# A change to a kernel

A Trainium2 kernel in Tile for eight cores. Each change is traced through the code before it is run; then its result is given, and at the end why.

## The inputs

From the reference program:

~~~python
D_MODEL = 1024
BATCH = 1
SEQ = 1024
DEPTH = 1
HEAD_DIM = 64
D_MIX = D_MODEL
DIFF_HEADS = (3 * D_MIX) // (8 * HEAD_DIM)
DIFF_DV = HEAD_DIM
DIFF_DK = HEAD_DIM // 2
DSA_HEADS = (3 * D_MIX) // (8 * HEAD_DIM)
DSA_DH = HEAD_DIM
DSA_LATENT = 2 * HEAD_DIM
N_IDX_HEADS = 8
D_IDX = 64
DSA_TOPK_MAX = 256
RET_HEADS = D_MIX // HEAD_DIM - DIFF_HEADS - DSA_HEADS
RET_DK = HEAD_DIM
RET_DV = HEAD_DIM
RET_CHUNK = 128
Q_BLOCK = 128
ROPE_BASE = 10000.0
NORM_EPS = 1e-6
NEG = -1e30
IDX_SCALE = (N_IDX_HEADS ** -0.5) * (D_IDX ** -0.5)
IN_SIZES = (
    DIFF_HEADS * 2 * DIFF_DK,
    DIFF_HEADS * 2 * DIFF_DK,
    DIFF_HEADS * DIFF_DV,
    DSA_HEADS * DSA_DH,
    DSA_LATENT,
    N_IDX_HEADS * D_IDX,
    D_IDX,
    N_IDX_HEADS,
    RET_HEADS * RET_DK,
    RET_HEADS * RET_DK,
    RET_HEADS * RET_DV,
    D_MIX,
)
IN_COLS = sum(IN_SIZES)
kernel_name = "hymba_style_diff_dsa_retention_trunk"
_drawn_inputs = setup_float32
def setup_float32(seed: int = 0) -> dict:
    key = jax.random.key(0)
    ks = jax.random.split(key, 11)
    f32 = jnp.float32
    x = jax.random.normal(ks[0], (BATCH, SEQ, D_MODEL), f32)
    attn_norm = 1.0 + 0.02 * jax.random.normal(ks[1], (DEPTH, D_MODEL), f32)
    w_in = jax.random.normal(ks[2], (DEPTH, D_MODEL, IN_COLS), f32) * D_MODEL ** -0.5
    diff_lambda = 0.1 * jax.random.normal(ks[3], (DEPTH, 4, DIFF_DK), f32)
    diff_norm = 1.0 + 0.02 * jax.random.normal(ks[4], (DEPTH, DIFF_DV), f32)
    kv_norm = 1.0 + 0.02 * jax.random.normal(ks[5], (DEPTH, DSA_LATENT), f32)
    w_uk = jax.random.normal(ks[6], (DEPTH, DSA_HEADS, DSA_DH, DSA_LATENT), f32) * DSA_LATENT ** -0.5
    w_uv = jax.random.normal(ks[7], (DEPTH, DSA_HEADS, DSA_LATENT, DSA_DH), f32) * DSA_LATENT ** -0.5
    ret_norm = 1.0 + 0.02 * jax.random.normal(ks[8], (DEPTH, RET_DV), f32)
    w_out = jax.random.normal(ks[9], (DEPTH, D_MIX, D_MODEL), f32) * (D_MIX ** -0.5) * (2 * DEPTH) ** -0.5
    final_norm = 1.0 + 0.02 * jax.random.normal(ks[10], (D_MODEL,), f32)
    return {"x": x, "attn_norm": attn_norm, "w_in": w_in, "diff_lambda": diff_lambda,
            "diff_norm": diff_norm, "kv_norm": kv_norm, "w_uk": w_uk, "w_uv": w_uv,
            "ret_norm": ret_norm, "w_out": w_out, "final_norm": final_norm}
def setup_float32(seed=0):
    import zlib
    import numpy as np
    out = dict(_drawn_inputs(seed))
    spreads = {}
    factors = {'attn_norm': 4.254,
     'diff_lambda': 3.831,
     'diff_norm': 8.0,
     'kv_norm': 8.0,
     'ret_norm': 8.0,
     'final_norm': 2.922}
    for name, (base, spread) in spreads.items():
        noise = np.random.default_rng([zlib.crc32(name.encode()), seed]).standard_normal(out[name].shape)
        drawn = base * np.exp(spread * noise) if base else spread * noise
        out[name] = __import__('jax').numpy.asarray(drawn.astype(out[name].dtype))
    for name, factor in factors.items():
        out[name] = (out[name] * factor).astype(out[name].dtype)
    return out
def setup_inputs():
    return {k: jnp.asarray(v).astype(jnp.bfloat16) for k, v in setup_float32(0).items()}
~~~

## The kernel

This version passes the check below. Parts that the changes do not touch are left out, as marked.

~~~python
import math
import ml_dtypes
import numpy as np
import concourse.bass as bass
from concourse import mybir
from concourse.libnrt import PhysicalAddress, get_dma_mask_from_physical, logical_to_physical_core_id
BF = mybir.dt.bfloat16
F32 = mybir.dt.float32
FH = mybir.dt.float16
A = mybir.AluOpType
AF = mybir.ActivationFunctionType
AX = mybir.AxisListType
NB = 16
C_DQ, C_DK, C_DV, C_SQ, C_CKV, C_IQ, C_IK, C_IW = 0, 384, 768, 1152, 1536, 1664, 2176, 2240
C_RQ, C_RK, C_RV, C_G, C_END = 2248, 2504, 2760, 3016, 4040
EPS = 1e-6
NEG = -1e30
def input_shard_spec():
    return {}
def tables():
    S = 1024
    t = np.arange(128)
# ... lines 23 to 44 left out
def kernel(tc, ins, outs):
    nc = tc.nc
    V, S, P, T = nc.vector, nc.scalar, nc.gpsimd, nc.tensor
    ALL = [list(range(8))]
# ... lines 49 to 52 left out
    iot_d = nc.inline_tensor(np.tile(np.arange(8, dtype=np.float32) * 1e30, (128, 1)).astype(np.float32), name="iot")
    import contextlib
    with contextlib.ExitStack() as es:
# ... lines 56 to 58 left out
        ET = mybir.EngineType
        def t_(shape, dt=F32, name=None, tag=None):
            return sb.tile(shape, dt, name=name, tag=tag or name)
        def mm(shape=(128, 512), dt=F32, name="mm"):
            return ps.tile(list(shape), dt, name=name, tag="mm", bufs=2)
        def acc(shape=(128, 512), dt=F32, name="acc"):
            return ps.tile(list(shape), dt, name=name, tag="acc", bufs=2)
        def s2():
            return ps.tile([128, 2, 512], F32, name="s2", tag="s2", bufs=2)
# ... lines 68 to 71 left out
        def wtile(name, c0, c1):
            return t_([128, 8, c1 - c0], BF, name)
        def wload(w, c0, c1, k0, k1):
            ld(out=w[:, k0:k1, :], in_=wv[:, k0:k1, c0:c1])
        def after(w, dep):
            V.tensor_copy(w, dep)
# ... lines 78 to 99 left out
        def bload(off, ap, n):
            ld(out=small[:, off:off + n], in_=ap.partition_broadcast(128))
# ... lines 102 to 111 left out
        wE = wtile("wE", C_SQ, C_CKV)
        wG = wtile("wG", C_G, C_END)
        wO = t_([128, 8, 1024], BF, "wO")
        wuk = t_([128, 3, 128], BF, "wuk")
        wuv = t_([128, 6, 64], BF, "wuv")
        onesb = t_([128, 128], BF, "onesb")
        V.memset(onesb[:], 1.0)
        warm = t_([128, 512], BF, "warm")
        V.memset(warm[:], 0.0)
        S.activation(warm[0:1, 0:1], onesb[0:1, 0:1], AF.Exp)
        wp = acc()
        for _ in range(11):
            T.matmul(wp[:], onesb[:], warm[:], start=True, stop=True)
        eighth = t_([128, 1], FH, "eighth")
        V.memset(eighth[:], 0.125)
# ... lines 127 to 146 left out
        NR = 8
# ... lines 148 to 154 left out
        V.tensor_copy(idb[:], idf[:])
        idh = t_([128, 128], FH, "idh")
        V.tensor_copy(idh[:], idf[:])
        def rstd(out, ssq, scale, n):
            P.tensor_scalar(out, ssq, scale, EPS, A.mult, A.add)
            P.tensor_tensor(out, out, mhalf[:, :n], A.pow)
        gt = mm((128, 8), BF, "gt")
        T.transpose(gt[:], gcol8[:], idb[0:8, 0:8])
        gcol = t_([128, 8], F32, "gcol")
        V.tensor_copy(gcol[:], gt[:])
        xt = mm((128, 8, 128), BF, "xt")
        for k in range(8):
            T.transpose(xt[:, k, :], x_sb[:, k * 128:(k + 1) * 128], idb[:])
        for _ in range(9):
            T.matmul(wp[:], onesb[:], warm[:], start=True, stop=True)
        junk = t_([128, 1024], BF, "junk")
        ssq = t_([128, 1], F32, "ssq")
# ... lines 172 to 182 left out
        for e in range(2):
            q = slice(4 * e, 4 * e + 4)
            V.tensor_tensor(xg[:, q], xt[:, q], gcol[:, q].unsqueeze(2).to_broadcast([128, 4, 128]), A.mult)
            S.copy(xh[:, q], xg[:, q])
        for e in range(2):
            q = slice(4 * e, 4 * e + 4)
            V.tensor_tensor(xl[:, q], xg[:, q], xh[:, q], A.subtract)
        iq_p = mm()
        ik_p = acc()
        def iproj(o, c0, c1, h, ks):
            for k in ks:
                T.matmul(o[:, :c1 - c0], (xh, xl)[h][:, k, :], wA[:, k, c0 - C_CKV:c1 - C_CKV],
                         start=(h == 0 and k == 0), stop=(h == 1 and k == 7))
        iproj(ik_p, C_IK, C_RQ, 0, range(8))
        iproj(iq_p, C_IQ, C_IK, 0, range(4))
        rb = acc()
        T.matmul(rb[:, :128], onesf[:], dg[:], start=True, stop=True)
        iproj(ik_p, C_IK, C_RQ, 1, range(8))
        iproj(iq_p, C_IQ, C_IK, 0, range(4, 8))
# ... lines 202 to 213 left out
        ik_mine = t_([128, 2, 128], BF, "ik_mine")
        S.copy(ik_mine[:], ikt[:])
        n1 = cc1.remote_dma_broadcast_einops(ik_all[:].rearrange("p r a t -> p r (a t)"), ik_mine[:].rearrange("p a t -> p (a t)"),
                                             remote_sem=cc1.sems[0], repeat="R p f -> S p R f")
# ... lines 218 to 232 left out
        iqv = iq_p[:].rearrange("p (h d) -> p h d", h=8)
        S.copy(iqs[:, :, 0, :], iqv)
        after(wD[0:1, 0, 0:1], iqs[0:1, 0, 0, 0:1])
        V.tensor_tensor(iqs[:, :, 1, :], iqv, iqs[:, :, 0, :], A.subtract)
        ck_p = mm()
        for k in range(8):
            T.matmul(ck_p[:, 0:128], uT[:, k, :], wA[:, k, 0:128], start=(k == 0), stop=(k == 7))
# ... lines 240 to 242 left out
        def dk_mm(cks):
            for c, k in cks:
                T.matmul(dk_p[0:96, c * 128:(c + 1) * 128], wB[:, k, c * 96:(c + 1) * 96], uT[:, k, :],
                         start=(k == 0), stop=(k == 7))
# ... lines 247 to 256 left out
        for g in range(2):
            S.copy(iqT[:, 4 * g:4 * g + 4], iqt[:, 4 * g:4 * g + 4])
        V.scalar_tensor_tensor(mV[:, 390:518], ck_p[:, 0:128], crs[:], small[:, 1088:1216], A.mult, A.mult)
        dk_mm(cks[20:])
        S.copy(mT[0:96, 0:4, :], dk_p[0:96, :].rearrange("p (c t) -> p c t", c=4))
        r2, r3 = cc2.sems
        n2_ = cc2.remote_dma_broadcast_einops(aT[:].rearrange("p r a t -> p r (a t)"), mT[:].rearrange("p a t -> p (a t)"),
# ... lines 264 to 268 left out
        def head(h):
# ... lines 270 to 273 left out
            else:
                sps = [mm()[:], mm()[:]]
            for g in range(2):
                T.matmul(sps[g], iqT[:, h, :], ik_all[:, g * 4:g * 4 + 4, 0, :], start=True, stop=False)
                T.matmul(sps[g], iqT[:, h, :], ik_all[:, g * 4:g * 4 + 4, 1, :], start=False, stop=True)
            rl = rls if h == 7 else wk.tile([128, 1024], F32, name="rl")
            if heads[0] % 3:
# ... lines 281 to 286 left out
            else:
                o = sums[h]
                V.scalar_tensor_tensor(o[:], rl[:], sg[:, h:h + 1], fc[:, 0:1024] if h == 0 else o[:], A.mult, A.add)
        def pafter(w, dep):
            P.tensor_copy(w, dep)
# ... lines 292 to 298 left out
        def dq_mm(cks):
            for c, k in cks:
                T.matmul(dq_p[0:96, c * 128:(c + 1) * 128], wD[:, k, c * 96:(c + 1) * 96], uT[:, k, :],
                         start=(k == 0), stop=(k == 7))
# ... lines 303 to 308 left out
        dq_mm(cks[20:])
        dv_p = mm()
        for k in range(8):
            T.matmul(dv_p[:, 0:384], uT[:, k, :], wV[:, k, :], start=(k == 0), stop=(k == 7))
# ... lines 313 to 315 left out
        def reorder(dst, src):
            P.tensor_copy(dst, src.rearrange("p r (j i) -> p j r i", j=8))
# ... lines 318 to 320 left out
        for a in range(3):
            S.mul(qD[a * 32:a * 32 + 32, :, a, :], dq_p[a * 32:a * 32 + 32, :].rearrange("p (c t) -> p c t", c=4), 32 ** -0.5)
        S.copy(mV[:, 0:390].rearrange("p (h e) -> p h e", h=6)[:, :, 0:64], dv_p[:, 0:384].rearrange("p (h e) -> p h e", h=6))
        n3_ = cc2.remote_dma_broadcast_einops(aV[:], mV[:], remote_sem=r3, repeat="R (j i) f -> S (R i) j f",
                                              sizes={"j": 8, "i": NB})
        cc2.wait_inc(r3, n3_, acquire=[aV[:]])
        c2.__exit__(None, None, None)
        aR = t_([128, 8, 2, 128], BF, "aR", "xg")
        aW = t_([128, 8, 256], FH, "aW")
        co3 = tc.collective(replica_groups=ALL, shared_outs=[aR[:], aW[:]], sems=2)
        cc3 = co3.__enter__()
        mx = t_([128, 1], F32, "mx")
        V.tensor_tensor_reduce(score[:], score[:], rls[:], 1.0, -1e37, A.add, A.max, mx[:])
        lo = t_([128, 1], F32, "lo")
        jf = junk
        jb = t_([128, 1024], BF, "jb", "xl")
        V.tensor_tensor_reduce(jf[:], score[:], cbp[:], 1.0, 1e30, A.add, A.min, lo[:])
        pafter(wG[0:1, 0, 0:1], mV[0:1, 0:1])
        pafter(wG[0:1, 0, 512:513], mV[0:1, 0:1])
        pafter(wE[0:1, 0, 0:1], mV[0:1, 0:1])
        for g in range(2):
            ld(out=wG[:, :, 512 * g:512 * g + 512], in_=wv[:, :, C_G + 512 * g:C_G + 512 * g + 512])
        wload(wE, C_SQ, C_CKV, 0, 8)
        ld(out=wuk[:], in_=ins["w_uk"][0].rearrange("(c p) d r -> (p d) c r", p=2))
        ld(out=wuv[:], in_=ins["w_uv"][0].rearrange("h r d -> r h d"))
        def kT(c, j, p1=128):
            if c == 4:
                return cT[:, j, :]
            k, c = (kA, c) if c < 3 else (kA3, 0) if c == 3 else (kR, c - 5)
            return k[0:p1, c, j].rearrange("p r i -> p (r i)")
# ... lines 351 to 355 left out
        P.tensor_single_scalar(nst[:], stp[:], -1.0, A.mult)
        cnt = t_([128, 1], F32, "cnt")
        an = t_([128, 1], F32, "an")
        n2 = t_([128, 1], F32, "n2")
        mm_ = t_([128, 1], F32, "mm_")
        base = t_([128, 2], F32, "base")
        t1 = t_([128, 1], F32, "t1")
        m3 = t_([128, 2], F32, "m3")
        V.tensor_single_scalar(m3[:, 0:1], mx[:], 2.0 / 3, A.mult)
        V.tensor_single_scalar(m3[:, 1:2], mx[:], 1.0 / 3, A.mult)
        V.scalar_tensor_tensor(n2[:], lo[:], -1.0 / 3, m3[:, 0:1], A.mult, A.subtract)
        V.scalar_tensor_tensor(t1[:], lo[:], 2.0 / 3, m3[:, 1:2], A.mult, A.add)
        def probes(r):
            S.activation(jf[:], score[:], AF.Sign, bias=n2[:], accum_out=an[:])
            V.tensor_scalar(jb[:], score[:], t1[:], None, A.is_ge, A.add, accum_out=cnt[:])
            V.scalar_tensor_tensor(base[:, 0:1], stp[:, r:r + 1], -2.0 / 3 if r < NR - 1 else -1.25, t1[:], A.mult, A.add)
            V.scalar_tensor_tensor(base[:, 1:2], stp[:, r:r + 1], 1.0 / 3 if r < NR - 1 else 1.25, t1[:], A.mult, A.subtract)
        def narrow(r):
            V.tensor_single_scalar(an[:], an[:], -512.0, A.is_ge)
            V.scalar_tensor_tensor(mm_[:], cnt[:], 256.0, an[:], A.is_ge, A.add)
            V.scalar_tensor_tensor(n2[:], mm_[:], nst[:, r:r + 1], base[:, 1:2], A.mult, A.add)
            V.scalar_tensor_tensor(t1[:], mm_[:], stp[:, r:r + 1], base[:, 0:1], A.mult, A.add)
        acd = t_([128, 12, 128], BF, "acd")
        def diff_scores(j, pr, p1):
            n = 128 - NB * j
            sp = s2()
            for b in range(2):
                c = 2 * pr + b
                T.matmul(sp[:, b, 0:3 * n], kT(c, j, p1), qD[0:p1, c, :, NB * j:128], start=True, stop=False)
                T.matmul(sp[:, b, 0:3 * n].rearrange("p (a t) -> p a t", a=3)[:, :, 0:NB], bc[:, 0:128],
                         id6[:, 0:3, NB * j:NB * j + NB], start=False, stop=True)
            return sp[:, :, 0:3 * n].rearrange("p b (a t) -> p b a t", a=3)
        def diff_max(j, pr, direct=False):
            sv = diff_scores(j, pr, 96)
            dst = acd[:, 6 * pr:6 * pr + 6, NB * j:128].rearrange("p (b a) t -> p b a t", b=2)
            if j == 0:
                S.copy(dst, sv)
            elif direct:
                todo.append((dst, sv))
            else:
                tv = wk.tile([128, 2, 3, 128 - NB * j], BF, name="tv", bufs=4)
                S.copy(tv[:], sv)
                todo.append((dst, tv[:]))
        todo = []
        def fold():
            dst, tv = todo.pop(0)
            V.tensor_tensor(dst, tv, dst, A.max)
        do = [None, None]
        def diff_exp(j, pr):
            pT = pTs[j % 4]
            if do[pr] is None:
                do[pr] = acc()
            sv = diff_scores(j, pr, 128)
            S.activation(pT[:, 6 * pr:6 * pr + 6, NB * j:128].rearrange("p (b a) t -> p b a t", b=2), sv, AF.Exp)
        def diff_pv(j, pr):
            pT = pTs[j % 4]
            for m in range(6):
                h = 3 * pr + m // 2
                T.matmul(do[pr][:, m * 65:(m + 1) * 65], pT[:, 6 * pr + m, :], aV[:, j, h * 65:h * 65 + 65],
                         start=(j == 7 and m == 0), stop=(j == 0), skip_group_check=True)
        rT = t_([128, 8, 4, 128], BF, "rT", "wC")
        rps = {}
        def ret_mm(j):
            n = 128 - NB * j
            if j:
                P.memset(rT[:, j, :, 0:NB * j], 0.0)
            rp = rps[j] = mm()
            for c in range(2):
                T.matmul(rp[:, c * 2 * n:(c + 1) * 2 * n], kT(5 + c, j), rqB[:, c, :, NB * j:128], start=True, stop=True)
        def ret_ev(j, dve):
            n = 128 - NB * j
            (V.tensor_copy if dve else S.copy)(rT[:, j, :, NB * j:128], rps[j][:, 0:4 * n].rearrange("p (h t) -> p h t", h=4))
            dgv = rT[:, j, :, NB * j:NB * j + NB]
            P.tensor_tensor(dgv, dgv, bc[:, 128:].unsqueeze(1).to_broadcast([128, 4, NB]), A.mult)
        sqT = t_([128, 3, 128], FH, "sqT")
        qlT = t_([128, 6, 128], FH, "qlT")
        cT = t_([128, 8, 128], FH, "cT", "iqs")
        gts = t_([128, 1024], F32, "gts")
        y = t_([128, 1024], FH, "y")
        yT = t_([128, 8, 128], FH, "yT", "iqT")
        gps = [None, None]
        def gate_mm(g, ks=range(8)):
            if ks[0] == 0:
                gps[g] = mm()
            for k in ks:
                T.matmul(gps[g][:], uT[:, k, :], wG[:, k, g * 512:(g + 1) * 512], start=(k == 0), stop=(k == 7))
        def gate_act(g):
            th_ = t_([128, 512], F32, f"th{g}", "jb2" if g else "cbp")
            gv = gts[:, g * 512:(g + 1) * 512]
            S.activation(th_[:], gps[g][:], AF.Tanh, scale=0.5)
            S.copy(gv, gps[g][:])
            P.tensor_tensor(th_[:], th_[:], gv, A.mult)
            P.tensor_tensor(gv, th_[:], gv, A.add)
        def head_norm(o, n, gate, dst, i):
            sq2 = t_([128, n, 64], F32, f"sq2{i}")
            ss = t_([128, n], F32, f"ss{i}")
            P.tensor_tensor(sq2[:], o, o, A.mult)
            def red():
                V.tensor_reduce(ss[:], sq2[:], AX.X, A.add)
            def fin():
                rstd(ss[:], ss[:], 1.0 / 64, n)
                P.tensor_tensor(sq2[:], o, gate, A.mult)
                P.tensor_tensor(dst, sq2[:], ss[:].unsqueeze(2).to_broadcast([128, n, 64]), A.mult)
            return red, fin
        nv = t_([128, 2, 64], F32, "nv")
        lv = small[:, 1280:1408].rearrange("p (a b d) -> p a b d", a=2, b=2)
        lp = t_([128, 2, 32], F32, "lp")
        ls = t_([128, 2], F32, "ls")
        nlam = t_([128, 1], F32, "nlam")
        P.tensor_single_scalar(nv[:, 0, :], small[:, 1024:1088], 0.5 * 0.8, A.mult)
        P.tensor_single_scalar(nv[:, 1, :], small[:, 1216:1280], 0.5, A.mult)
        P.tensor_tensor(lp[:], lv[:, :, 0], lv[:, :, 1], A.mult)
        rqk = t_([128, 8, 2, 32], F32, "rqk")
        cosT = fc[:, 1024:1280].rearrange("p (h d) -> p h d", h=8)
        sinT = fc[:, 1280:1536].rearrange("p (h d) -> p h d", h=8)
        ro = t_([128, 8, 2, 32], BF, "ro")
        rof = ro[:].rearrange("p h a d -> p (h a d)")
        ra = t_([128, 8, 32], F32, "ra")
        rb1 = t_([128, 8, 32], F32, "rb1")
        ra2 = t_([128, 8, 32], F32, "ra2")
        rb2 = t_([128, 8, 32], F32, "rb2")
        def rotate(q):
            P.tensor_tensor(ra[:, q], rqk[:, q, 0], cosT[:, q], A.mult)
            P.tensor_tensor(rb1[:, q], rqk[:, q, 1], sinT[:, q], A.mult)
            P.tensor_tensor(ro[:, q, 0], ra[:, q], rb1[:, q], A.subtract)
            P.tensor_tensor(ra2[:, q], rqk[:, q, 0], sinT[:, q], A.mult)
            P.tensor_tensor(rb2[:, q], rqk[:, q, 1], cosT[:, q], A.mult)
            P.tensor_tensor(ro[:, q, 1], ra2[:, q], rb2[:, q], A.add)
        sqp = [None]
        def sq_mm():
            sq_p = sqp[0] = mm()
            for c in range(3):
                for k in range(8):
                    T.matmul(sq_p[:, c * 128:(c + 1) * 128], wE[:, k, c * 128:(c + 1) * 128], uT[:, k, :],
                             start=(k == 0), stop=(k == 7))
        qlp = []
        def ql_mm():
            for g in range(2):
                ql_p = mm()
                qlp.append(ql_p)
                for m in range(3):
                    h = 2 * m + g
                    p0 = (h % 2) * 64
                    T.matmul(ql_p[:, m * 128:(m + 1) * 128], wuk[p0:p0 + 64, h // 2, :], sqT[p0:p0 + 64, h // 2, :],
                             start=True, stop=True)
        def ql_ev():
            for g in range(2):
                V.tensor_single_scalar(qlT[:, g:6:2, :], qlp[g][:, 0:384].rearrange("p (h t) -> p h t", h=3), 64 ** -0.5, A.mult)
        units = [(j, pr) for j in range(8) for pr in range(2)]
        pos = [0]
        def maxes(n, direct=False):
            for j, pr in units[pos[0]:pos[0] + n]:
                diff_max(j, pr, direct)
            pos[0] += n
        def folds(n):
            for _ in range(n):
                fold()
        eu = [(j, pr) for pr in range(2) for j in range(7, -1, -1)]
        epos = [0, 0]
        def exps(n):
            for _ in range(n):
                if epos[0] < 16:
                    diff_exp(*eu[epos[0]])
                    epos[0] += 1
                while epos[1] < epos[0] - 2:
                    diff_pv(*eu[epos[1]])
                    epos[1] += 1
        def pvs():
            while epos[1] < epos[0]:
                diff_pv(*eu[epos[1]])
                epos[1] += 1
        maxes(4)
        rqk_p = mm()
        for k in range(8):
            T.matmul(rqk_p[:], uT[:, k, :], wC[:, k, 0:512], start=(k == 0), stop=(k == 7))
        probes(0)
        maxes(2, True)
        S.copy(rqk[:], rqk_p[:].rearrange("p (h a d) -> p h a d", h=8, a=2))
        rotate(slice(4, 8))
        folds(4)
        maxes(2)
        rv_p = mm()
        for k in range(8):
            T.matmul(rv_p[:, 0:256], uT[:, k, :], wC[:, k, 512:768], start=(k == 0), stop=(k == 7))
        narrow(0)
        probes(1)
        S.copy(mW[:], rv_p[:, 0:256])
        maxes(2)
        folds(4)
        rt = mm((128, 2, 128), BF, "rt")
        for c in range(2):
            T.transpose(rt[:, c, :], rof[:, 256 + c * 128:384 + c * 128], idb[:])
        S.copy(mR[:], rt[:])
        maxes(2)
        r4, r5 = cc3.sems
        n4 = cc3.remote_dma_broadcast_einops(aR[:].rearrange("p r a t -> p r (a t)"), mR[:].rearrange("p a t -> p (a t)"),
                                             remote_sem=r4, repeat="R p f -> S p R f")
        n5 = cc3.remote_dma_broadcast_einops(aW[:], mW[:], remote_sem=r5, repeat="R (j i) f -> S (R i) j f",
                                             sizes={"j": 8, "i": NB})
        for g in range(2):
            pafter(wO[0:1, 4 * g, 0:1], mR[0:1, 0, 0:1])
            ld(out=wO[:, 4 * g:4 * g + 4, :], in_=wov[:, 4 * g:4 * g + 4, :])
        bload(0, ins["final_norm"][:], 1024)
        rotate(slice(0, 4))
        gate_mm(0)
        narrow(1)
        probes(2)
        maxes(4, True)
        folds(len(todo))
        gate_act(0)
        ct = mm((128, 8, 128), FH, "ct")
        for j in range(8):
            T.transpose(ct[:, j, :], aV[:, j, 390:518], idh[:])
        narrow(2)
        at = ps.tile([128, 12, 128], BF, name="at", tag="s2", bufs=2)
        for m in range(12):
            T.transpose(at[:, m, :], acd[:, m, :], idb[:])
        cc3.wait_inc(r4, n4, acquire=[aR[:]])
        cc3.wait_inc(r5, n5, acquire=[aW[:]])
        co3.__exit__(None, None, None)
        for c in range(2):
            reorder(kR[:, c], aR[:, :, c, :])
        probes(3)
        S.copy(cT[:], ct[:])
        V.tensor_reduce(nmd[:, :, 0:67:33], at[:].rearrange("p (c a) t -> p c a t", c=4), AX.X, A.max, negate=True)
        gate_mm(1)
        rt2 = mm((128, 2, 128), BF, "rt2")
        for c in range(2):
            T.transpose(rt2[:, c, :], rof[:, c * 128:c * 128 + 128], idb[:])
        gate_act(1)
        narrow(3)
        probes(4)
        for pr in range(2):
            np_ = s2()
            for b in range(2):
                c = 2 * pr + b
                for a in range(3):
                    T.matmul(np_[96:128, b, a * 128:(a + 1) * 128], nmd[:, c, a * 32:(a + 1) * 32], idb[:], start=True, stop=True)
            S.copy(qD[96:128, 2 * pr:2 * pr + 2, :, :], np_[96:128, :, 0:384].rearrange("p b (a t) -> p b a t", a=3))
        sq_mm()
        for a in range(2):
            S.copy(rqB[a * 64:a * 64 + 64, :, a, :], rt2[a * 64:a * 64 + 64, :, :])
        V.tensor_reduce(ls[:], lp[:], AX.X, A.add)
        S.activation(ls[:], ls[:], AF.Exp)
        P.tensor_tensor(nlam[:], ls[:, 1:2], ls[:, 0:1], A.subtract)
        P.tensor_single_scalar(nlam[:], nlam[:], -(0.8 - 0.6 * math.exp(0.0)), A.add)
        ga = gts[:, 0:384].rearrange("p (h d) -> p h d", h=6)
        gb = gts[:, 384:768].rearrange("p (h d) -> p h d", h=6)
        gc = gts[:, 768:1024].rearrange("p (h d) -> p h d", h=4)
        P.tensor_tensor(gc, gc, nv[:, 1:2, :].to_broadcast([128, 4, 64]), A.mult)
        P.tensor_tensor(ga, ga, nv[:, 0:1, :].to_broadcast([128, 6, 64]), A.mult)
        narrow(4)
        probes(5)
        S.copy(sqT[:], sqp[0][:, 0:384].rearrange("p (c t) -> p c t", c=3))
        exps(3)
        ql_mm()
        exps(1)
        narrow(5)
        probes(6)
        ql_ev()
        exps(3)
        ret_mm(0)
        ret_mm(1)
        narrow(6)
        probes(7)
        ret_ev(0, True)
        ret_ev(1, True)
        exps(3)
        ret_mm(2)
        ret_mm(3)
        narrow(7)
        lo = t1
        S.activation(jf[:], score[:], AF.Sign, bias=n2[:], accum_out=an[:])
        ret_ev(2, False)
        ret_ev(3, False)
        ret_mm(4)
        ret_mm(5)
        exps(2)
        ret_ev(4, False)
        ret_ev(5, False)
        ret_mm(6)
        ret_mm(7)
        exps(1)
        ret_ev(6, False)
        ret_ev(7, False)
        z = t_([128, 1024], F32, "z", "ik_all")
        V.tensor_scalar(z[:], score[:], lo[:], 3 * NEG, A.is_lt, A.mult)
        V.tensor_tensor(z[:], z[:], score[:], A.subtract)
        e_ = t_([128, 1], F32, "e_")
        V.tensor_scalar(e_[:], an[:], 0.5e30, 256.5e30, A.mult, A.add)
        z8 = t_([128, 8], F32, "z8")
        V.max(z8[:], z[:])
        e2 = t_([128, 1], F32, "e2")
        V.tensor_single_scalar(e2[:], e_[:], 0.5e30, A.max)
        few = t_([128, 1], F32, "few")
        V.tensor_scalar(few[:], e_[:], -0.25e30, -1e29, A.is_lt, A.mult)
        pen = t_([128, 8], F32, "pen")
        V.scalar_tensor_tensor(pen[:], iot[:], e2[:], z8[:], A.subtract, A.max)
        nthr = t_([128, 1], F32, "nthr")
        V.tensor_reduce(nthr[:], pen[:], AX.X, A.min)
        thr = t_([128, 1], F32, "thr")
        V.scalar_tensor_tensor(thr[:], nthr[:], -1.0, few[:], A.mult, A.add)
        maskb = t_([128, 8, 8, NB], BF, "maskb", "rqk")
        for js in (slice(0, 2), slice(2, 8)):
            V.tensor_scalar(maskb[:, js], score[:].rearrange("p (r j i) -> p j r i", r=8, j=8)[:, js], thr[:], NEG, A.is_lt, A.mult)
        exps(1)
        ro_p = mm()
        for j in range(8):
            for h in range(4):
                T.matmul(ro_p[:, h * 64:(h + 1) * 64], rT[:, j, h, :], aW[:, j, h * 64:(h + 1) * 64],
                         start=(j == 0 and h == 0), stop=(j == 7), skip_group_check=True)
        exps(2)
        acs = t_([128, 6, 128], BF, "acs", "acd")
        scA = t_([128, 2496], F32, "scA", "wA")
        scB = t_([128, 960], F32, "scB", "wD")
        sc = []
        o = 0
        for j in range(8):
            if j == 4:
                o = 0
            n = 6 * (128 - NB * j)
            sc.append((scA if j < 4 else scB)[:, o:o + n].rearrange("p (h t) -> p h t", h=6))
            o += n
        def dsa_max(j):
            n = 128 - NB * j
            sp = s2()
            mk = maskb[:, j].rearrange("p r i -> p (r i)")
            for b in range(2):
                o = sp[:, b, 0:3 * n]
                T.matmul(o, kT(4, j), qlT[:, 3 * b:3 * b + 3, NB * j:128], start=True, stop=False)
                T.matmul(o, mk, id6[:, 0:3, NB * j:128], start=False, stop=True)
            sv = sp[:, :, 0:3 * n].rearrange("p b (a t) -> p b a t", a=3)
            S.copy(sc[j].rearrange("p (b a) t -> p b a t", b=2), sv)
            dv = acs[:, :, NB * j:128]
            if j == 0:
                S.copy(acs[:, :, 0:NB], sc[0][:, :, 0:NB])
            else:
                V.tensor_tensor(dv, sc[j], sc[0][:, :, NB:128] if j == 1 else dv, A.max)
        rd = t_([128, 2, 6], F32, "rd")
        od = t_([128, 6, 64], F32, "od")
        dt1 = t_([128, 2, 6, 64], F32, "dt1", "wE")
        def divide(pr):
            dov = do[pr][:, 0:390].rearrange("p (m e) -> p m e", e=65)
            V.reciprocal(rd[:, pr], dov[:, :, 64])
            rdo = rd[:, pr].rearrange("p (h c) -> p h c", c=2)[:, :, 1]
            V.tensor_scalar(rdo, rdo, nlam[:], None, A.mult)
            def rest():
                V.tensor_tensor(dt1[:, pr], dov[:, :, 0:64], rd[:, pr].unsqueeze(2).to_broadcast([128, 6, 64]), A.mult)
            return rest
        dsa_max(0)
        orr = t_([128, 4, 64], F32, "orr")
        S.copy(orr[:], ro_p[:, 0:256].rearrange("p (h d) -> p h d", h=4))
        pvs()
        divide(0)()
        na = head_norm(orr[:], 4, gc, y[:, 768:1024].rearrange("p (h d) -> p h d", h=4), 0)
        for j in range(1, 8):
            dsa_max(j)
            if j == 3:
                na[0]()
                na[1]()
        op = [acc(), acc()]
        def oproj(ks, last=False):
            for g in range(2):
                for k in ks:
                    T.matmul(op[g][:], yT[:, k, :], wO[:, k, g * 512:(g + 1) * 512], start=False, stop=(last and k == ks[-1]))
        at2 = [None, None]
        nms = t_([128, 6], F32, "nms")
        dm = t_([128, 6, 128], BF, "dm")
        mb = s2()
        for b in range(2):
            at2[b] = mm((128, 3, 128), BF, "at2")
            for m in range(3):
                T.transpose(at2[b][:, m, :], acs[:, 3 * b + m, :], idb[:])
        dv1 = divide(1)
        yt = mm((128, 2, 128), FH, "yt")
        for b in range(2):
            h3 = slice(3 * b, 3 * b + 3)
            V.tensor_reduce(nms[:, h3], at2[b][:], AX.X, A.max, negate=True)
            if b == 0:
                for h in range(3):
                    S.mul(dm[:, h], idb[:], nms[:, h:h + 1])
                for k in range(2):
                    T.transpose(yt[:, k, :], y[:, (6 + k) * 128:(7 + k) * 128], idh[:])
            else:
                V.tensor_tensor(dm[:, h3], id6[:, 0:3], nms[:, h3].unsqueeze(2).to_broadcast([128, 3, 128]), A.mult)
            T.matmul(mb[:, b, 0:384], onesb[:], dm[:, h3], start=True, stop=True)
        dv1()
        for g in range(2):
            T.matmul(op[g][:], idb[:], x_sb[:, g * 512:(g + 1) * 512], start=True, stop=False)
        S.copy(yT[:, 6:8, :], yt[:])
        dtv = dt1[:].rearrange("p b (h c) d -> p (b h) c d", c=2)
        P.tensor_tensor(od[:], dtv[:, :, 0], dtv[:, :, 1], A.add)
        nb = head_norm(od[:], 6, ga, y[:, 0:384].rearrange("p (h d) -> p h d", h=6), 1)
        oproj((6,))
        yt = mm((128, 3, 128), FH, "yt")
        ol = s2()
        lr = mm((128, 8))
        def dsa_exp(j):
            mv = mb[:, :, 0:384].rearrange("p b (a t) -> p b a t", a=3)[:, :, :, NB * j:128]
            pT = pTs[j % 4][:, 6 * (j // 4):6 * (j // 4) + 6, NB * j:128]
            if j < 2:
                for b in range(2):
                    h3 = slice(3 * b, 3 * b + 3)
                    V.tensor_tensor(sc[j][:, h3], sc[j][:, h3], mv[:, b], A.add)
                    S.activation(pT[:, h3], sc[j][:, h3], AF.Exp)
            else:
                sv = sc[j].rearrange("p (b a) t -> p b a t", b=2)
                V.tensor_tensor(sv, sv, mv, A.add)
                S.activation(pT, sc[j], AF.Exp)
        def dsa_pv(j):
            pT = pTs[j % 4][:, 6 * (j // 4):6 * (j // 4) + 6]
            for b in range(2):
                T.matmul(ol[:, b, 0:384].rearrange("p (a t) -> p a t", a=3)[:, :, NB * j:128], aV[:, j, 390:518],
                         pT[:, 3 * b:3 * b + 3, NB * j:128], start=(j == 0), stop=(j == 7), skip_group_check=True)
            q0 = (0, 0, 0, 0, 64, 64, 96, 96)[j]
            for h in range(6):
                T.matmul(lr[q0:128, h:h + 1], pT[:, h, q0:128], eighth[:], start=(j == 0 and h == 0), stop=(j == 7),
                         skip_group_check=True)
        for j, q0 in ((5, 64), (7, 96)):
            P.memset(pTs[j % 4][:, 6:12, q0:NB * j], 0.0)
        oa = t_([128, 8, 1024], BF, "oa", "wG")
        P.memset(oa[:], 0.0)
        c4 = tc.collective(replica_groups=ALL, shared_outs=[oa[:]], sems=4)
        cc4 = c4.__enter__()
        dsa_exp(0)
        dsa_exp(1)
        dsa_pv(0)
        dsa_exp(2)
        dsa_pv(1)
        dsa_exp(3)
        nb[0]()
        nb[1]()
        dsa_pv(2)
        dsa_exp(4)
        dsa_pv(3)
        oproj((7,))
        dsa_exp(5)
        dsa_pv(4)
        dsa_exp(6)
        dsa_pv(5)
        dsa_exp(7)
        dsa_pv(6)
        dsa_pv(7)
        for k in range(3):
            T.transpose(yt[:, k, :], y[:, k * 128:(k + 1) * 128], idh[:])
        olT = t_([128, 6, 128], FH, "olT", "dm")
        S.mul(olT[:, 0:3], ol[:, 0, 0:384].rearrange("p (a t) -> p a t", a=3), 0.0625)
        V.tensor_single_scalar(olT[:, 3:6], ol[:, 1, 0:384].rearrange("p (a t) -> p a t", a=3), 0.0625, A.mult)
        S.copy(yT[:, 0:3, :], yt[:])
        S.activation(junk[0:1, 0:1], onesb[0:1, 0:1], AF.Sqrt)
        rl = t_([128, 6], F32, "rl_")
        V.reciprocal(rl[:], lr[:, 0:6])
        V.tensor_tensor(gb, gb, rl[:].unsqueeze(2).to_broadcast([128, 6, 64]), A.mult)
        ob = mm()
        for h in range(6):
            T.matmul(ob[:, h * 64:h * 64 + 64], olT[:, h, :], wuv[:, h, :], start=True, stop=True, skip_group_check=True)
        yd = y[:, 384:768].rearrange("p (h d) -> p h d", h=6)
        obv = ob[:, 0:384].rearrange("p (h d) -> p h d", h=6)
        for hs in (slice(0, 2), slice(2, 6)):
            V.tensor_tensor(yd[:, hs], obv[:, hs], gb[:, hs], A.mult)
        oproj((0, 1))
        yt3 = mm((128, 3, 128), FH, "yt3")
        for i in range(3):
            T.transpose(yt3[:, i, :], y[:, (3 + i) * 128:(4 + i) * 128], idh[:])
            if i == 0:
                S.copy(yT[:, 3, :], yt3[:, 0])
        S.copy(yT[:, 4:6, :], yt3[:, 1:3])
        oproj((2, 3, 4, 5), True)
        fsq = t_([128, 3], F32, "fsq")
        hn = t_([128, 1024], F32, "hn", "score")
        om = t_([128, 1024], BF, "om", "xh")
        frs = t_([128, 1], F32, "frs")
        for g in range(2):
            S.activation(junk[:, g * 512:(g + 1) * 512], op[g][:], AF.Square, accum_out=fsq[:, g:g + 1])
            V.tensor_tensor(hn[:, g * 512:(g + 1) * 512], op[g][:], small[:, g * 512:(g + 1) * 512], A.mult)
            if g == 0:
                V.tensor_scalar(fsq[:, 2:3], fsq[:, 0:1], 1.0 / 1024, EPS, A.mult, A.add)
        S.activation(frs[:], fsq[:, 1:2], AF.Sqrt, bias=fsq[:, 2:3], scale=1.0 / 1024)
        V.reciprocal(frs[:], frs[:])
        V.tensor_scalar(om[:, 0:640], hn[:, 0:640], frs[:], None, A.mult)
        S.mul(om[:, 640:1024], hn[:, 640:1024], frs[:])
        ov = outs[0][0].rearrange("(j r i) d -> r j i d", j=8, r=8, i=NB)
        ms.close()
        for arm in tc.SwitchCoreId([ET.Pool]):
            rank = arm.logical % 8
            def at(logical):
                return logical_to_physical_core_id(logical, arm.node_id_4, trn_type="TRN2")
            def some(mask):
                on = [e for e in range(16) if mask >> e & 1][:8]
                return sum(1 << e for e in on)
            me, to = at(arm.logical), at(arm.logical - rank)
            pt = PhysicalAddress.from_phys(to, node_id=arm.node_id_4)
            if rank:
                for r in range(4):
                    cc4.remote_sem_update(cc4.sems[r], pid=arm.pa.pnc, routing_id=arm.pa.rid, dma_engine_mask=get_dma_mask_from_physical(me, me))
            cc4.remote_dma(oa[:, rank, :], om[:], remote_sem=cc4.sems[rank // 2], pid=pt.pnc,
                           routing_id=pt.rid, dma_engine_mask=some(get_dma_mask_from_physical(me, to)))
        for r in range(4):
            cc4.wait_inc(cc4.sems[r], 16, acquire=[oa[:, 2 * r:2 * r + 2, :]])
        c4.__exit__(None, None, None)
        for r in range(8):
            ld(out=ov[r], in_=oa[:, r, :])
~~~

## The check

Each version is built for the chip and then run in the instruction-level simulator with its race detector on. The run must end, and the outputs must be finite and agree with the reference within bounds. A version can fail by a data race, a semaphore race, a deadlock, NaN or inf, wrong values, a read of memory that it has not written, or a refusal by the build. The simulator fills memory that was never written with NaN and refuses most reads of bytes that still belong to an earlier tile. Tile gives a tile its slot at its first write; tiles of one tag take their slots in the order in which the code first writes them, while other ready work may be reordered; a deadlock over slots is found when the kernel is built. The race detector takes semaphore waits and drains, with what follows from them, as order. Queue order serves between TensorE's matmuls and transposes, except in the row-tile case below; on another engine it does not order a compute instruction's write after an earlier compute instruction's read, whatever the distance. It also counts as data races, when nothing orders them, two engines on one PSUM bank and 32-partition quadrant, reads included; two matmuls from different row tiles of one tiling mode into one bank and quadrant; and two Pool instructions in which different Q7 cores both read or both write the same 16 partitions, the cores being counted from each operand's start partition. A wait on an engine's compute instruction covers its earlier compute instructions. Most reads of SBUF or PSUM bytes last written under another tensor's name are refused, padding included.

## Change 1, to the kernel above

~~~diff
--- before.py
+++ after.py
@@ -407,6 +407,9 @@
                 do[pr] = acc()
             sv = diff_scores(j, pr, 128)
             S.activation(pT[:, 6 * pr:6 * pr + 6, NB * j:128].rearrange("p (b a) t -> p b a t", b=2), sv, AF.Exp)
+        def busy(n):
+            for _ in range(n):
+                T.matmul(do[0][:, 390:512], onesb[:], warm[:, 0:122], start=False, stop=False, skip_group_check=True)
         def diff_pv(j, pr):
             pT = pTs[j % 4]
             for m in range(6):
@@ -417,8 +420,6 @@
         rps = {}
         def ret_mm(j):
             n = 128 - NB * j
-            if j:
-                P.memset(rT[:, j, :, 0:NB * j], 0.0)
             rp = rps[j] = mm()
             for c in range(2):
                 T.matmul(rp[:, c * 2 * n:(c + 1) * 2 * n], kT(5 + c, j), rqB[:, c, :, NB * j:128], start=True, stop=True)
@@ -604,43 +605,49 @@
         gc = gts[:, 768:1024].rearrange("p (h d) -> p h d", h=4)
         P.tensor_tensor(gc, gc, nv[:, 1:2, :].to_broadcast([128, 4, 64]), A.mult)
         P.tensor_tensor(ga, ga, nv[:, 0:1, :].to_broadcast([128, 6, 64]), A.mult)
+        for j in range(1, 8):
+            P.memset(rT[:, j, :, 0:NB * j], 0.0)
+        oa = t_([128, 8, 1024], BF, "oa", "wG")
+        def oa_zero(n):
+            for _ in range(n):
+                P.memset(oa[:, oaz[0], :], 0.0)
+                oaz[0] += 1
+        oaz = [0]
+        oa_zero(4)
         narrow(4)
         probes(5)
+        exps(2)
         S.copy(sqT[:], sqp[0][:, 0:384].rearrange("p (c t) -> p c t", c=3))
-        exps(3)
+        exps(2)
         ql_mm()
-        exps(1)
+        busy(10)
         narrow(5)
         probes(6)
         ql_ev()
-        exps(3)
+        exps(2)
+        busy(6)
         ret_mm(0)
         ret_mm(1)
         narrow(6)
         probes(7)
         ret_ev(0, True)
-        ret_ev(1, True)
-        exps(3)
+        exps(2)
+        busy(4)
         ret_mm(2)
-        ret_mm(3)
+        oa_zero(2)
         narrow(7)
         lo = t1
+        exps(1)
         S.activation(jf[:], score[:], AF.Sign, bias=n2[:], accum_out=an[:])
-        ret_ev(2, False)
-        ret_ev(3, False)
-        ret_mm(4)
-        ret_mm(5)
-        exps(2)
-        ret_ev(4, False)
-        ret_ev(5, False)
-        ret_mm(6)
-        ret_mm(7)
         exps(1)
-        ret_ev(6, False)
-        ret_ev(7, False)
         z = t_([128, 1024], F32, "z", "ik_all")
         V.tensor_scalar(z[:], score[:], lo[:], 3 * NEG, A.is_lt, A.mult)
         V.tensor_tensor(z[:], z[:], score[:], A.subtract)
+        ret_ev(1, True)
+        ret_ev(2, True)
+        ret_mm(3)
+        ret_mm(4)
+        exps(2)
         e_ = t_([128, 1], F32, "e_")
         V.tensor_scalar(e_[:], an[:], 0.5e30, 256.5e30, A.mult, A.add)
         z8 = t_([128, 8], F32, "z8")
@@ -653,17 +660,21 @@
         V.scalar_tensor_tensor(pen[:], iot[:], e2[:], z8[:], A.subtract, A.max)
         nthr = t_([128, 1], F32, "nthr")
         V.tensor_reduce(nthr[:], pen[:], AX.X, A.min)
+        ret_ev(3, False)
+        ret_ev(4, False)
+        ret_mm(5)
+        ret_mm(6)
+        exps(1)
         thr = t_([128, 1], F32, "thr")
         V.scalar_tensor_tensor(thr[:], nthr[:], -1.0, few[:], A.mult, A.add)
         maskb = t_([128, 8, 8, NB], BF, "maskb", "rqk")
         for js in (slice(0, 2), slice(2, 8)):
             V.tensor_scalar(maskb[:, js], score[:].rearrange("p (r j i) -> p j r i", r=8, j=8)[:, js], thr[:], NEG, A.is_lt, A.mult)
+        ret_ev(5, False)
+        ret_ev(6, False)
+        ret_mm(7)
         exps(1)
-        ro_p = mm()
-        for j in range(8):
-            for h in range(4):
-                T.matmul(ro_p[:, h * 64:(h + 1) * 64], rT[:, j, h, :], aW[:, j, h * 64:(h + 1) * 64],
-                         start=(j == 0 and h == 0), stop=(j == 7), skip_group_check=True)
+        ret_ev(7, False)
         exps(2)
         acs = t_([128, 6, 128], BF, "acs", "acd")
         scA = t_([128, 2496], F32, "scA", "wA")
@@ -702,22 +713,36 @@
             def rest():
                 V.tensor_tensor(dt1[:, pr], dov[:, :, 0:64], rd[:, pr].unsqueeze(2).to_broadcast([128, 6, 64]), A.mult)
             return rest
+        divide(0)()
         dsa_max(0)
+        pvs()
+        ro_p = mm()
+        for j in range(8):
+            for h in range(4):
+                T.matmul(ro_p[:, h * 64:(h + 1) * 64], rT[:, j, h, :], aW[:, j, h * 64:(h + 1) * 64],
+                         start=(j == 0 and h == 0), stop=(j == 7), skip_group_check=True)
+        dsa_max(1)
         orr = t_([128, 4, 64], F32, "orr")
         S.copy(orr[:], ro_p[:, 0:256].rearrange("p (h d) -> p h d", h=4))
-        pvs()
-        divide(0)()
         na = head_norm(orr[:], 4, gc, y[:, 768:1024].rearrange("p (h d) -> p h d", h=4), 0)
-        for j in range(1, 8):
+        dsa_max(2)
+        divide(1)()
+        dtv = dt1[:].rearrange("p b (h c) d -> p (b h) c d", c=2)
+        dsa_max(3)
+        na[0]()
+        na[1]()
+        P.tensor_tensor(od[:], dtv[:, :, 0], dtv[:, :, 1], A.add)
+        nb = head_norm(od[:], 6, ga, y[:, 0:384].rearrange("p (h d) -> p h d", h=6), 1)
+        for j in range(4, 8):
             dsa_max(j)
-            if j == 3:
-                na[0]()
-                na[1]()
+        oa_zero(2)
         op = [acc(), acc()]
         def oproj(ks, last=False):
             for g in range(2):
                 for k in ks:
                     T.matmul(op[g][:], yT[:, k, :], wO[:, k, g * 512:(g + 1) * 512], start=False, stop=(last and k == ks[-1]))
+        for _ in range(4):
+            T.matmul(op[0][:], onesb[:], warm[:], start=True, stop=True)
         at2 = [None, None]
         nms = t_([128, 6], F32, "nms")
         dm = t_([128, 6, 128], BF, "dm")
@@ -726,7 +751,6 @@
             at2[b] = mm((128, 3, 128), BF, "at2")
             for m in range(3):
                 T.transpose(at2[b][:, m, :], acs[:, 3 * b + m, :], idb[:])
-        dv1 = divide(1)
         yt = mm((128, 2, 128), FH, "yt")
         for b in range(2):
             h3 = slice(3 * b, 3 * b + 3)
@@ -739,13 +763,9 @@
             else:
                 V.tensor_tensor(dm[:, h3], id6[:, 0:3], nms[:, h3].unsqueeze(2).to_broadcast([128, 3, 128]), A.mult)
             T.matmul(mb[:, b, 0:384], onesb[:], dm[:, h3], start=True, stop=True)
-        dv1()
         for g in range(2):
             T.matmul(op[g][:], idb[:], x_sb[:, g * 512:(g + 1) * 512], start=True, stop=False)
         S.copy(yT[:, 6:8, :], yt[:])
-        dtv = dt1[:].rearrange("p b (h c) d -> p (b h) c d", c=2)
-        P.tensor_tensor(od[:], dtv[:, :, 0], dtv[:, :, 1], A.add)
-        nb = head_norm(od[:], 6, ga, y[:, 0:384].rearrange("p (h d) -> p h d", h=6), 1)
         oproj((6,))
         yt = mm((128, 3, 128), FH, "yt")
         ol = s2()
@@ -773,18 +793,16 @@
                          skip_group_check=True)
         for j, q0 in ((5, 64), (7, 96)):
             P.memset(pTs[j % 4][:, 6:12, q0:NB * j], 0.0)
-        oa = t_([128, 8, 1024], BF, "oa", "wG")
-        P.memset(oa[:], 0.0)
         c4 = tc.collective(replica_groups=ALL, shared_outs=[oa[:]], sems=4)
         cc4 = c4.__enter__()
         dsa_exp(0)
         dsa_exp(1)
+        nb[0]()
+        nb[1]()
         dsa_pv(0)
         dsa_exp(2)
         dsa_pv(1)
         dsa_exp(3)
-        nb[0]()
-        nb[1]()
         dsa_pv(2)
         dsa_exp(4)
         dsa_pv(3)
@@ -794,26 +812,27 @@
         dsa_exp(6)
         dsa_pv(5)
         dsa_exp(7)
+        for k in range(3):
+            T.transpose(yt[:, k, :], y[:, k * 128:(k + 1) * 128], idh[:])
+        V.tensor_copy(yT[:, 0:3, :], yt[:])
         dsa_pv(6)
         dsa_pv(7)
-        for k in range(3):
-            T.transpose(yt[:, k, :], y[:, k * 128:(k + 1) * 128], idh[:])
         olT = t_([128, 6, 128], FH, "olT", "dm")
         S.mul(olT[:, 0:3], ol[:, 0, 0:384].rearrange("p (a t) -> p a t", a=3), 0.0625)
         V.tensor_single_scalar(olT[:, 3:6], ol[:, 1, 0:384].rearrange("p (a t) -> p a t", a=3), 0.0625, A.mult)
-        S.copy(yT[:, 0:3, :], yt[:])
         S.activation(junk[0:1, 0:1], onesb[0:1, 0:1], AF.Sqrt)
         rl = t_([128, 6], F32, "rl_")
         V.reciprocal(rl[:], lr[:, 0:6])
         V.tensor_tensor(gb, gb, rl[:].unsqueeze(2).to_broadcast([128, 6, 64]), A.mult)
         ob = mm()
+        oproj((0,))
         for h in range(6):
             T.matmul(ob[:, h * 64:h * 64 + 64], olT[:, h, :], wuv[:, h, :], start=True, stop=True, skip_group_check=True)
         yd = y[:, 384:768].rearrange("p (h d) -> p h d", h=6)
         obv = ob[:, 0:384].rearrange("p (h d) -> p h d", h=6)
         for hs in (slice(0, 2), slice(2, 6)):
             V.tensor_tensor(yd[:, hs], obv[:, hs], gb[:, hs], A.mult)
-        oproj((0, 1))
+        oproj((1,))
         yt3 = mm((128, 3, 128), FH, "yt3")
         for i in range(3):
             T.transpose(yt3[:, i, :], y[:, (3 + i) * 128:(4 + i) * 128], idh[:])
~~~

### Trace

1. The diff in order.
 - `busy(n)` is new: matmuls into `do[0][:, 390:512]` (tag `acc`) from `onesb` and `warm`.
 - `ret_mm` loses its `P.memset(rT...)`; seven memsets now stand in one loop before `narrow(4)`.
 - `oa` (tag `wG`) is created earlier and zeroed by `oa_zero` in parts 4, 2, 2.
 - `exps`, `ret_mm` and `ret_ev` are re-interleaved (tags `s2`, `mm`, `acc`).
 - `ro_p` moves after `dsa_max(0)` and `pvs()`; `divide(0)` moves before it and `divide(1)` after `dsa_max(2)`; `od` and `nb` follow.
 - Four warm-up matmuls go into `op[0]`; `dv1` is removed.
 - `nb[0]`, `nb[1]`, the `yt` transposes and the `yT[:, 0:3]` copy move up, the copy now on VectorE; `oproj((0, 1))` is split.

2. `busy`. Does `do[0]` exist and hold cleared bits when it runs? `exps(2)` and `exps(2)` precede `busy(10)`. After the first pair `epos` is [2, 0]. The third exp gives epos[0]=3, so `diff_pv(7,0)` is issued; the fourth issues `diff_pv(6,0)`. `diff_pv(7,0)` at m=0 has `start=True`. The Trainium skill's PSUM page says that such a matmul clears the bits of the whole 2 KiB bank on the quadrants it writes, so the first `busy` matmul overwrites columns 390 to 511 and later ones add. Both matmuls are TensorE writes to one bank of one tile, where queue order serves.

3. Does `busy` disturb the sums? Columns 0..389 hold 6*65 = 390 values, and 390:512 is 122 columns, matching `warm[:, 0:122]`. With `start=False` no bit is cleared. `warm` is zero except `warm[0,0]`, which `S.activation(warm[0:1, 0:1], ... AF.Exp)` sets to e, so column 390 gathers about 2.7 per matmul, finite. `divide` reads `do[pr][:, 0:390]` only. The last call, `busy(4)`, comes at epos[0]=8 with `diff_pv` issued up to index 5; the `stop` at j=0 is index 7. Whether a left-out tile shares the tag `warm` cannot be seen; none printed does.

4. Count of `exps`: 2+2+2+2+1+1+2+1+1+2 = 16, as 3+1+3+3+2+1+1+2 = 16 before. At the end epos is [16, 14]. `divide(0)` stands before `pvs()`: is `do[0]` complete? Pair 0 is units 0..7, all issued by 14. `pvs()` issues units 14 and 15, and `divide(1)` comes two `dsa_max` calls later.
 `pTs` reuse: exp i overwrites the slot of unit i-4 in the same half; before exp i the PVs up to i-3 are issued. Example: exp 4 (j=3) follows PV 0 and PV 1. The write-after-read is in program order, which Tile tracks.

5. The `mm` slots, two buffers, in first-write order: sq_p, ql0, ql1, rps0..rps7, ro_p, at2[0], at2[1], yt, lr, yt (second), ob, yt3. Could a slot wait on an evacuation written later?
 - ql1 needs sq_p: `S.copy(sqT...)` precedes `ql_mm()`.
 - rps0 and rps1 need ql0 and ql1: `ql_ev()` precedes.
 - rps2 needs rps0: `ret_ev(0, True)` precedes `ret_mm(2)`.
 - rps3 and rps4 need rps1 and rps2: `ret_ev(1)` and `ret_ev(2)` directly precede.
 - rps5 and rps6 follow `ret_ev(3)` and `ret_ev(4)`; rps7 follows `ret_ev(5)`.
 - ro_p needs rps6, evacuated; at2[0] needs rps7, and `ret_ev(7, False)` is before.
 - at2[1] needs ro_p: `S.copy(orr...)` is before.
 Every wait points backwards.

6. The tail of that chain. `lr` is first written in `dsa_pv(0)`, taking at2[1]'s slot after its reduce; the second `yt`, now written before `dsa_pv(6)`, takes the first `yt`'s slot, freed by `S.copy(yT[:, 6:8, :], yt[:])`. So `lr` and `yt` are live together, two slots. `ob` then waits for `V.tensor_copy(yT[:, 0:3, :], yt[:])`, and yt3 for `V.reciprocal(rl[:], lr[:, 0:6])`; both stand earlier than the waiting write.

7. The `acc` slots: `op[0]` follows `do[0]`, `op[1]` follows `do[1]`. The four warm-ups are now the first write of `op[0]`. TensorE may stop there until the reads of `divide(0)` end; those depend on `diff_pv` and `nlam`, issued earlier. Later `T.matmul(op[g][:], idb[:], x_sb..., start=True)` overwrites the warm-up, so no value leaks into the output. `s2` tiles are each evacuated inside their own helper until `mb` and `ol`, which are unmoved.

8. `rT`. Who writes each byte before `ro_p` reads? For j=3 the memset covers 0:48 and `ret_ev(3)` covers 48:128; for j=7, 0:112 and 112:128; for j=0 `ret_ev(0)` covers all 128. The regions are disjoint, so memset and copy need no mutual order. The slot comes from `wC`, last read by the `rv_p` matmuls well before. `ret_ev(7, False)` stands before `ro_p`. The Pool memsets start at partition 0 on all 128 partitions, so each Q7 core keeps its own.

9. `oa` takes `wG`'s slot: 8*1024*2 = 16384 bytes for both. `wG` is last read by `gate_mm(1)`, issued before. `oaz = [0]` is set before `oa_zero(4)`; the indices run 0..3, 4..5, 6..7, eight in all. All stand before `c4.__enter__()`, so the opening of `shared_outs=[oa[:]]` still comes after every local write. No `oa` write remains behind it except the remote ones.

10. `divide` moved. `rd`, `od` and `dt1` are defined before `divide(0)()`. `dt1` takes `wE`'s slot, last read in `sq_mm()`; 3072 bytes into 6144. `od` is added on Pool from SBUF `dt1` after both halves are written, and `head_norm(od[:], 6, ga, ...)` reads `od` afterwards. No Pool operand is in PSUM. `dtv` and `nb` keep their names, and no `dv1` use remains.

11. The `yt` transposes read `y[:, 0:384]`, written by `nb[1]()`, which now stands before `dsa_pv(0)`. Is `ss` ready there? `nb[0]()` reduces `sq21`, filled by Pool when `nb` was made. The VectorE copy reads 2-byte PSUM and writes SBUF, which is legal. `oproj((0,))` reads `yT[:, 0]` after that copy; the block order 6, 7, 0, 1, 2..5 has each block once, and only the last call stops.

12. PSUM collisions: `busy` shares a bank only with `diff_pv`, same engine, with `onesb` and pT both K=128, one row tile. `divide` reads that bank after all of them, and Tile orders engines by bank within a tile. The row-tiled `ql_mm` writes other banks.

13. Selection chain: `S.activation(jf..., bias=n2..., accum_out=an[:])` still follows `narrow(7)`, and `e_` reads `an` later; `z` still follows `lo = t1`. The added exps do not touch `an`, `n2` or `score`.

14. Weighing: no step leaves a fault. The riskiest new access is `busy` into the open bank of `do[0]`; `start=(j == 7 and m == 0)` already issued and the read limit `0:390` in `divide` close it. The left-out lines (tag of `warm`, pool buffers) carry the remaining doubt. The forecast is that the version passes.

Verdict before the run: it passes the check (chance of passing: 88 in 100).

### Result

The version passed the check.

## Why change 1 passed

A near version read memory that it had not written, or went out of bounds:

~~~text
concourse.bass_interp.WorkerFailure: Worker process crashed during simulation: 1 (exit code 1), 5 (exit code 1), 6 (exit code 1), 7 (exit code 1), 8 (exit code 1)
Worker 1 raised RuntimeError: Attempt to read data for psum tensor acc_877 (id: 50) accessed memory that's potentially conflicting with
- acc_319 (line 65, id: 9)
(The other workers' errors are in this exception's `raised`, and on stderr.)
~~~

From that version to this one:

~~~diff
--- before.py
+++ after.py
@@ -618,9 +618,8 @@
         probes(5)
         exps(2)
-        busy(8)
         S.copy(sqT[:], sqp[0][:, 0:384].rearrange("p (c t) -> p c t", c=3))
         exps(2)
         ql_mm()
-        busy(4)
+        busy(10)
         narrow(5)
         probes(6)
~~~

The likeliest break was `busy`, which accumulates into a bank with `start=False`. A matmul without the start flag adds wherever the written-bit is set, and to add is to read the old bytes. The PSUM page states this rule; the refusal is the simulator's.

Here `exps(2)` twice precedes `busy(10)`. At the third exp `epos[0]` is 3, so `diff_pv(7, 0)` is issued, and its m=0 matmul has `start=(j == 7 and m == 0)`. That clears the bits of the whole 2 KiB bank, columns 390 to 511 included, although it writes only 0:65. The first `busy` matmul therefore overwrites 122 columns, and the next nine add to data written under `do[0]`'s own name. `divide` reads only `do[pr][:, 0:390]`, so these columns never reach the output.

The near version placed `busy(8)` after the first `exps(2)`. With `epos` at [2, 0] no `diff_pv` had run, so `do[0]` had no write and the bits were those left by the previous tile in that slot. The message says that reading `acc_877` conflicts with `acc_319`, a tile made at line 65, the `return` in `acc`. It names no instruction, but the lines that differ are only `busy` calls, which write `do[0]`, so `acc_877` is `do[0]` and `acc_319` the earlier `acc` tile. Dropping `busy(8)`, with the call behind the first `diff_pv` raised from 4 to 10, removed the read.

On a chip. No chip run of this version is shown, and a pass in the simulator leaves that open.

The trace in hindsight. Step 2 decided it: it counted `epos` to [2, 0] after the first pair, found `diff_pv(7,0)` at the third exp, and tied the cleared bank to the first `busy` matmul; step 14 named that as the riskiest access. The near version's failure confirms that point. One remark in step 7 is too wide: not every `s2` tile before `mb` is evacuated inside its own helper, since `diff_max` with `direct` leaves that to a later `fold()`, and `at` and `np_` are read outside a helper. Those lines are not changed, and the `s2` tiles of `diff_exp` and `dsa_max`, which are re-interleaved, do fit the remark, so the conclusion stands. The recounts hold: 390 + 122 = 512 columns, sixteen exps, the order of the `mm` slots, and 3072 bytes of `dt1` in 6144. Doubts left open in steps 3 and 14, whether an unseen tile shares the tag `warm` and the pool sizes, rested on left-out lines; the pass settles them for the simulator.

To carry over. When filler matmuls with `start=False` are added to an accumulation tile, count the helper loops to confirm that a `start=True` matmul into that same bank and quadrants has already been issued, and that no reader covers the filler's columns.
